# A change to a kernel

A Trainium2 kernel in Tile for eight cores. Each change is traced through the code before it is run; then its result is given, and at the end why.

## The reference

~~~python
import jax, jax.numpy as jnp
from jax import lax
import numpy as np
D_MODEL = 4096
BATCH = 1
SEQ = 256
DEPTH = 1
HEAD_DIM = 128
DILATED_GROUPS = ((128, 1), (512, 4), (2048, 16))
N_GROUPS = len(DILATED_GROUPS)
HEADS_PER_GROUP = D_MODEL // 512
N_HEADS = HEADS_PER_GROUP * N_GROUPS
QKV_WIDTH = N_HEADS * HEAD_DIM
ATTN_WIDTH = HEADS_PER_GROUP * HEAD_DIM
FOURIER_WIDTH = D_MODEL // 2
FOURIER_GROUPS = 8
FOURIER_GROUP_DIM = FOURIER_WIDTH // FOURIER_GROUPS
N_BRANCHES = 2
ROPE_THETA = 10000.0
NORM_EPS = 1e-6
NEG_INF = -1e30
IN_SPLITS = (QKV_WIDTH, QKV_WIDTH, QKV_WIDTH, ATTN_WIDTH, FOURIER_WIDTH, FOURIER_WIDTH, N_BRANCHES * D_MODEL)
IN_WIDTH = sum(IN_SPLITS)
kernel_name = "hybrid_dilated_attn_fnet_gated_block"
def rms_norm(x, gain):
    xf = x.astype(jnp.float32)
    y = xf * lax.rsqrt(jnp.mean(xf * xf, axis=-1, keepdims=True) + NORM_EPS)
    return (y * gain.astype(jnp.float32)).astype(x.dtype)
def rotary(t, positions):
    half = t.shape[-1] // 2
    inv_freq = ROPE_THETA ** (-jnp.arange(half, dtype=jnp.float32) * (2.0 / t.shape[-1]))
    ang = positions.astype(jnp.float32)[:, None] * inv_freq[None, :]
    cos = jnp.cos(ang)[None, :, None, :]
    sin = jnp.sin(ang)[None, :, None, :]
    t1, t2 = t[..., :half], t[..., half:]
    return jnp.concatenate([t1 * cos - t2 * sin, t2 * cos + t1 * sin], axis=-1)
def banded_attention(q, k, v, radius):
    n, L, h, dh = q.shape
    blk = radius
    nb = -(-L // blk)
    pad = nb * blk - L
    q = jnp.pad(q, ((0, 0), (0, pad), (0, 0), (0, 0))).reshape(n, nb, blk, h, dh)
    kv_pad = ((0, 0), (blk, pad + blk), (0, 0), (0, 0))
    k = jnp.pad(k, kv_pad).reshape(n, nb + 2, blk, h, dh)
    v = jnp.pad(v, kv_pad).reshape(n, nb + 2, blk, h, dh)
    def neighbours(t):
        return jnp.concatenate([t[:, :-2], t[:, 1:-1], t[:, 2:]], axis=2)
    kb, vb = neighbours(k), neighbours(v)
    s = jnp.einsum('nbqhd,nbkhd->nbhqk', q, kb) * (dh ** -0.5)
    qpos = jnp.arange(nb)[:, None] * blk + jnp.arange(blk)[None, :]
    kpos = (jnp.arange(nb)[:, None] - 1) * blk + jnp.arange(3 * blk)[None, :]
    rel = kpos[:, None, :] - qpos[:, :, None]
    valid = (jnp.abs(rel) <= radius) & (kpos[:, None, :] >= 0) & (kpos[:, None, :] < L)
    s = jnp.where(valid[None, :, None], s, NEG_INF)
    lse = jax.nn.logsumexp(s, axis=-1)
    p = jnp.exp(s - lse[..., None])
    o = jnp.einsum('nbhqk,nbkhd->nbqhd', p, vb).reshape(n, nb * blk, h, dh)[:, :L]
    lse = lse.transpose(0, 1, 3, 2).reshape(n, nb * blk, h)[:, :L]
    return o, lse
def dilated_attention(q, k, v, window, dilation):
    b, s, h, dh = q.shape
    sub = s // dilation
    def to_classes(t):
        return t.reshape(b, sub, dilation, h, dh).transpose(0, 2, 1, 3, 4).reshape(b * dilation, sub, h, dh)
    o, lse = banded_attention(to_classes(q), to_classes(k), to_classes(v), window // (2 * dilation))
    o = o.reshape(b, dilation, sub, h, dh).transpose(0, 2, 1, 3, 4).reshape(b, s, h, dh)
    lse = lse.reshape(b, dilation, sub, h).transpose(0, 2, 1, 3).reshape(b, s, h)
    return o, lse
def setup_float32(seed: int = 0) -> dict:
    key = jax.random.key(0)
    ks = jax.random.split(key, 9)
    f32 = jnp.float32
    x = jax.random.normal(ks[0], (BATCH, SEQ, D_MODEL), f32)
    norm_gain = 1.0 + 0.02 * jax.random.normal(ks[1], (DEPTH, D_MODEL), f32)
    w_in = jax.random.normal(ks[2], (DEPTH, D_MODEL, IN_WIDTH), f32) * D_MODEL ** -0.5
    gate_bias = 0.01 * jax.random.normal(ks[3], (DEPTH, N_BRANCHES * D_MODEL), f32)
    w_branch_attn = jax.random.normal(ks[4], (DEPTH, ATTN_WIDTH, D_MODEL), f32) * ATTN_WIDTH ** -0.5
    w_branch_fourier = jax.random.normal(ks[5], (DEPTH, FOURIER_WIDTH, D_MODEL), f32) * FOURIER_WIDTH ** -0.5
    w_out = jax.random.normal(ks[6], (DEPTH, D_MODEL, D_MODEL), f32) * D_MODEL ** -0.5
    final_norm_gain = 1.0 + 0.02 * jax.random.normal(ks[7], (D_MODEL,), f32)
    return {"x": x, "norm_gain": norm_gain, "w_in": w_in, "gate_bias": gate_bias,
            "w_branch_attn": w_branch_attn, "w_branch_fourier": w_branch_fourier,
            "w_out": w_out, "final_norm_gain": final_norm_gain}
def reference_float32(x, norm_gain, w_in, gate_bias, w_branch_attn, w_branch_fourier, w_out, final_norm_gain):
    b, s, _ = x.shape
    dtype = x.dtype
    positions = jnp.arange(s, dtype=jnp.int32)
    offsets = np.cumsum(IN_SPLITS)[:-1].tolist()
    for layer in range(DEPTH):
        h = rms_norm(x, norm_gain[layer])
        proj = h @ w_in[layer]
        q, k, v, z_attn, u_four, z_four, gates = jnp.split(proj, offsets, axis=-1)
        q = rotary(q.astype(jnp.float32).reshape(b, s, N_HEADS, HEAD_DIM), positions)
        k = rotary(k.astype(jnp.float32).reshape(b, s, N_HEADS, HEAD_DIM), positions)
        v = v.astype(jnp.float32).reshape(b, s, N_HEADS, HEAD_DIM)
        outs, lses = [], []
        for g, (window, dilation) in enumerate(DILATED_GROUPS):
            hs = slice(g * HEADS_PER_GROUP, (g + 1) * HEADS_PER_GROUP)
            o_g, lse_g = dilated_attention(q[:, :, hs], k[:, :, hs], v[:, :, hs], window, dilation)
            outs.append(o_g)
            lses.append(lse_g)
        outs = jnp.stack(outs, axis=0)
        alpha = jax.nn.softmax(jnp.stack(lses, axis=0), axis=0)
        o_attn = jnp.sum(alpha[..., None] * outs, axis=0).reshape(b, s, ATTN_WIDTH).astype(dtype)
        branch_attn = (o_attn * jax.nn.silu(z_attn)) @ w_branch_attn[layer]
        u = u_four.astype(jnp.float32).reshape(b, s, FOURIER_GROUPS, FOURIER_GROUP_DIM)
        y_four = jnp.fft.fft2(u, axes=(1, 3), norm="ortho").real.reshape(b, s, FOURIER_WIDTH).astype(dtype)
        branch_four = (y_four * jax.nn.silu(z_four)) @ w_branch_fourier[layer]
        gate_logits = gates + gate_bias[layer]
        g_attn, g_four = jnp.split(gate_logits, N_BRANCHES, axis=-1)
        mixed = jax.nn.sigmoid(g_attn) * branch_attn + jax.nn.sigmoid(g_four) * branch_four
        x = x + mixed @ w_out[layer]
    return rms_norm(x, final_norm_gain)
_drawn_inputs = setup_float32
def setup_float32(seed=0):
    import zlib
    import numpy as np
    out = dict(_drawn_inputs(seed))
    spreads = {}
    factors = {'norm_gain': 8.0, 'gate_bias': 41.931, 'final_norm_gain': 7.981}
    for name, (base, spread) in spreads.items():
        noise = np.random.default_rng([zlib.crc32(name.encode()), seed]).standard_normal(out[name].shape)
        drawn = base * np.exp(spread * noise) if base else spread * noise
        out[name] = __import__('jax').numpy.asarray(drawn.astype(out[name].dtype))
    for name, factor in factors.items():
        out[name] = (out[name] * factor).astype(out[name].dtype)
    return out
def setup_inputs():
    return {k: jnp.asarray(v).astype(jnp.bfloat16) for k, v in setup_float32(0).items()}
def reference(**inputs):
    out = reference_float32(**{k: v.astype(jnp.float32) for k, v in inputs.items()})
    return jax.tree.map(lambda v: v.astype(jnp.bfloat16), out)
~~~

## The kernel

This version passes the check below.

~~~python
import numpy as np
import ml_dtypes
import concourse.bass as bass
from concourse import mybir
from concourse.replica_groups import get_cc_xor_peer_info, get_hbm_peer
BF = mybir.dt.bfloat16
F16 = mybir.dt.float16
F32 = mybir.dt.float32
ALU = mybir.AluOpType
ACTF = mybir.ActivationFunctionType
PSUM = bass.MemoryType.PSUM
P = 128
S = 256
D = 4096
KT = D // P
WSUM = 4
CH = 2
PE = mybir.EngineType.PE
SP = mybir.EngineType.SP
DVE = mybir.EngineType.DVE
ACT = mybir.EngineType.Activation
POOL = mybir.EngineType.Pool
SCALE = 128 ** -0.5
EPS = 1e-6
GROUP = [list(range(8))]
def input_shard_spec():
    every = ("core_a", "core_b", "hbm")
    return {
        "w_branch_attn": (None, None, every),
        "w_branch_fourier": (None, None, every),
        "w_out": (None, None, every),
        "final_norm_gain": (every,),
    }
def _constants():
    pos = np.arange(S, dtype=np.float64)
    inv = 10000.0 ** (-np.arange(64) * 2.0 / 128.0)
    ang = pos[None, :] * inv[:, None]
    cos = np.concatenate([np.cos(ang), np.cos(ang)], 0)
    sin = np.concatenate([-np.sin(ang), np.sin(ang)], 0)
    rope = np.stack([cos, sin], 1)
    f = 2 * np.pi * np.outer(pos, pos) / S
    c, s = np.cos(f), np.sin(f)
    d1 = np.concatenate([c, s], 1) / 16.0
    dft = d1[0:P]
    d = pos[:, None] - pos[None, :]
    comb = np.stack([np.where(d[0:P, 0:16] % m == 0, 0.0, -1e30) for m in (4, 16)], 1)
    return {
        "rope": rope.reshape(P, 512).astype(np.float16),
        "dft": dft.astype(np.float16),
        "comb": comb.reshape(P, 32).astype(ml_dtypes.bfloat16),
    }
def kernel(tc, ins, outs):
    nc = tc.nc
    x = ins["x"][0]
    w_in = ins["w_in"][0]
    out = outs[0][0]
    const = {k: nc.inline_tensor(v, name="const_" + k) for k, v in _constants().items()}
    w_a = w_in[:, 0:6144].rearrange("(kt p) (t c) -> p kt t c", p=P, c=1024)
    w_b = w_in[:, 6144:10240].rearrange("(kt p) (t c) -> p kt t c", p=P, c=1024)
    w_uz = w_in[:, 10240:14336].rearrange("(kt p) (t c) -> p kt t c", p=P, c=2048)
    w_g = w_in[:, 14336:22528].rearrange("(kt p) (t c) -> p kt t c", p=P, c=4096)
    def rsqrt(ap):
        nc.scalar.activation(ap, ap, ACTF.Sqrt)
        nc.vector.reciprocal(ap, ap)
    def gather(dst, src):
        with tc.collective(replica_groups=GROUP, shared_outs=[dst], sems=1) as cc:
            cc.remote_dma_broadcast_einops(dst, src, remote_sem=cc.sems[0], repeat="R p f -> S p R f")
            cc.wait_inc(cc.sems[0], 16, acquire=[dst])
    with (
        tc.tile_pool(name="keep", bufs=1) as keep,
        tc.tile_pool(name="gw", bufs=3) as gpool,
        tc.tile_pool(name="work", bufs=2) as work,
        tc.tile_pool(name="ps", bufs=1, space=PSUM) as ps,
        tc.manual_schedule(engines={PE, SP, DVE, ACT}),
    ):
        def bank(b, shape, dtype=F32, name="ps"):
            return ps.tile(shape, dtype, name=f"{name}_b{b}", tag=f"{name}_b{b}", offset=2048 * b)
        gain32 = keep.tile([P, KT], F32, name="gain32")
        xh = keep.tile([P, KT, S], F16, name="xh")
        rope = keep.tile([P, 2, S], F32, name="rope")
        dft = keep.tile([P, 2, 512], F16, name="dft")
        mask = keep.tile([P, 1024], BF, name="mask")
        ident = keep.tile([P, P], F16, name="ident")
        gain_rows = keep.tile([KT, P], BF, name="gain_rows")
        gbias = gain_rows[0:8, :]
        hbias = keep.tile([P, 8], F32, name="hbias")
        fgain = keep.tile([P, 512], BF, name="fgain")
        xres = keep.tile([P, 2, 512], BF, name="xres")
        ones = keep.tile([P, P], BF, name="ones")
        rstd = keep.tile([P, 512], F32, name="rstd")
        rcol = keep.tile([P, 2], F32, name="rcol")
        rcol4 = keep.tile([P, 2], F32, name="rcol4")
        stage = keep.tile([P, 2, 5, S], F16, name="stage")
        full = keep.tile([P, 10, S], F16, name="full")
        usb = keep.tile([P, 2, S], F16, name="usb")
        silf = keep.tile([P, 512], F32, name="silf")
        sila = keep.tile([P, S], F32, name="sila")
        tg = keep.tile([P, 8, S], F32, name="tg")
        oa = keep.tile([P, S], BF, name="oa")
        yf = keep.tile([P, 512], BF, name="yf")
        oa_all = keep.tile([P, 8, S], BF, name="oa_all")
        yf_all = keep.tile([P, 8, 512], BF, name="yf_all")
        warm = work.tile([P, 512], BF, name="warm", tag="w2", bufs=5)
        xsum = keep.tile([P, 4, KT // 2, P], F16, name="xsum")
        pid = nc.sync.partition_id()
        odd = pid % 2
        pair = pid // 2
        nc.vector.memset(ident[:], 0.0)
        nc.vector.memset(warm[:], 0.0)
        nc.vector.memset(ones[:], 1.0)
        nc.gpsimd.dma_start(out=gain_rows[:], in_=ins["norm_gain"][0].rearrange("(kt p) -> kt p", p=P))
        nc.gpsimd.affine_select(
            out=ident[:], in_=ident[:], compare_op=ALU.not_equal, fill=1.0, base=0, pattern=[[-1, P]], channel_multiplier=1
        )
        wp = bank(7, [P, 512], name="warm")
        def warm_up(n):
            for i in range(n):
                nc.tensor.matmul(wp[:], lhsT=warm[:, 0:P], rhs=warm[:], start=True, stop=True)
        warm_up(5)
        gp = bank(6, [P, KT], name="gain")
        nc.tensor.matmul(gp[:], lhsT=gain_rows[:], rhs=ident[0:KT, 0:KT], start=True, stop=True)
        nc.vector.tensor_copy(gain32[:], gp[:])
        warm_up(2)
        gw = []
        def load_gate_unit(u):
            g = gpool.tile([P, KT, S], BF, name="gw", tag="gw")
            gw.append(g)
            for q in (0, 4, 1, 5, 2, 3, 6, 7) if u < 2 else range(8):
                nc.sync.dma_start(
                    out=g[:, q * 4:(q + 1) * 4, :],
                    in_=w_b[:, q * 4:(q + 1) * 4, bass.ds(odd * 2 + 1, 1), bass.ds(pair * S, S)].rearrange("p k t c -> p (k t) c") if u == 0
                    else w_uz[:, q * 4:(q + 1) * 4, 1, bass.ds(pid * S, S)] if u == 1
                    else w_g[:, q * 4:(q + 1) * 4, (u - 2) // 2, bass.ds(pid * 512 + (u - 2) % 2 * S, S)],
                )
        with (
            tc.tile_pool(name="w1", bufs=6) as w1pool,
            tc.tile_pool(name="xt", bufs=3) as xtpool,
        ):
            acc = xtpool.tile([P, 1024], F32, name="acc", bufs=1)
            rope16 = xtpool.tile([P, 2, S], F16, name="rope16", bufs=1)
            parts2 = xtpool.tile([P, 2, S], BF, name="parts2", bufs=1)
            pb = {b: bank(b, [P, 512], name="p1") for b in (0, 1, 2, 3, 5)}
            ssb = None
            comb = xtpool.tile([P, 32], BF, name="comb", bufs=1)
            jx = xtpool.tile([P, 1], BF, name="jx", bufs=1)
            def load_x(c, lo, hi, xt):
                nc.scalar.dma_start(out=xt[:, lo:hi, :], in_=x[:, (c * 4 + lo) * P:(c * 4 + hi) * P], transpose=True)
            def scale_x(c, xt):
                for j in range(4):
                    kt = c * 4 + j
                    nc.vector.tensor_scalar(
                        out=xh[:, kt, :], in0=xt[:, j, :], scalar1=gain32[:, kt:kt + 1], scalar2=None, op0=ALU.mult
                    )
                if c >= 4:
                    lo, hi = xh[:, (c - 4) * 4:(c - 3) * 4, :], xh[:, c * 4:(c + 1) * 4, :]
                    sums4 = [xsum[:, i, (c - 4) * 4:(c - 3) * 4, :] for i in range(4)]
                    for i, a, b in (
                        (0, lo[:, :, P:S], lo[:, :, 0:P]), (1, hi[:, :, P:S], sums4[0]),
                        (2, hi[:, :, P:S], lo[:, :, P:S]), (3, hi[:, :, 0:P], sums4[1]),
                    ):
                        nc.vector.tensor_tensor(out=sums4[i], in0=a, in1=b, op=ALU.subtract)
            def square_x(c, xt):
                sq = xtpool.tile([P, 1024], F32, name="sq", bufs=2)
                nc.scalar.activation(sq[:], xt[:].rearrange("p a b -> p (a b)"), ACTF.Square)
                if c == 0:
                    nc.gpsimd.tensor_copy(acc[:], sq[:])
                elif c == 7:
                    for n in (512, 256):
                        for a in (acc, sq):
                            nc.vector.tensor_tensor(out=a[:, 0:n], in0=a[:, 0:n], in1=a[:, n:2 * n], op=ALU.add)
                    nc.vector.tensor_tensor(out=acc[:, 0:256], in0=acc[:, 0:256], in1=sq[:, 0:256], op=ALU.add)
                else:
                    nc.gpsimd.tensor_tensor(out=acc[:], in0=acc[:], in1=sq[:], op=ALU.add)
            def use_x(c, xt):
                scale_x(c, xt)
                square_x(c, xt)
            xts = {}
            def fetch_x(c):
                xts[c] = xtpool.tile([P, 4, S], BF, name="xt")
                load_x(c, 0, 4, xts[c])
            def stats():
                ssb = bank(7, [P, 512], name="ss")
                nc.vector.tensor_copy(parts2[:, 0, :], acc[:, 0:256])
                nc.vector.tensor_tensor(out=parts2[:, 1, :], in0=acc[:, 0:256], in1=parts2[:, 0, :], op=ALU.subtract)
                for i in range(2):
                    nc.tensor.matmul(ssb[:, 0:256], lhsT=ones[:], rhs=parts2[:, i, :], start=i == 0, stop=i == 1, skip_group_check=True)
                for t in range(2):
                    for i in range(2):
                        nc.tensor.matmul(
                            ssb[:, 256 + t:257 + t], lhsT=parts2[:, i, t * P:(t + 1) * P], rhs=ones[:, 0:1],
                            start=False, stop=i == 1, skip_group_check=True,
                        )
                nc.vector.tensor_scalar(out=rstd[:, 0:256], in0=ssb[:, 0:256], scalar1=1.0 / D, scalar2=EPS, op0=ALU.mult, op1=ALU.add)
                nc.vector.tensor_scalar(out=rcol[:], in0=ssb[:, 256:258], scalar1=1.0 / D, scalar2=EPS, op0=ALU.mult, op1=ALU.add)
                rsqrt(rstd[:, 0:256])
                rsqrt(rcol[:])
                nc.vector.tensor_scalar(out=rcol4[:], in0=rcol[:], scalar1=0.25, scalar2=None, op0=ALU.mult)
                nc.vector.tensor_copy(rstd[:, 256:512], rstd[:, 0:256])
                for i in range(2):
                    nc.vector.tensor_tensor(out=rope[:, i, :], in0=rope16[:, i, :], in1=rstd[:, 0:256], op=ALU.mult)
            for c in range(KT // CH):
                if c == 0:
                    xts[0] = xtpool.tile([P, 4, S], BF, name="xt")
                    load_x(0, 0, 2, xts[0])
                    load_x(0, 2, 4, xts[0])
                    use_x(0, xts[0])
                elif c % 2 == 1 and 5 <= c <= 13:
                    use_x((c + 1) // 2, xts[(c + 1) // 2])
                    if c <= 11:
                        fetch_x((c + 3) // 2)
                w1 = w1pool.tile([P, CH, 1280], BF, name="w1")
                for j in range(CH):
                    kt = c * CH + j
                    nc.sync.dma_start(
                        out=w1[:, j, 0:768].rearrange("p (t c) -> p t c", c=S), in_=w_a[:, kt, bass.ds(odd * 3, 3), bass.ds(pair * S, S)]
                    )
                    if j == 0:
                        nc.sync.dma_start(
                            out=w1[:, :, 768:1024],
                            in_=w_b[:, kt:kt + CH, bass.ds(odd * 2, 1), bass.ds(pair * S, S)].rearrange("p k t c -> p (k t) c"),
                        )
                        nc.sync.dma_start(out=w1[:, :, 1024:1280], in_=w_uz[:, kt:kt + CH, 0, bass.ds(pid * S, S)])
                if c in (1, 3):
                    n = (c + 1) // 2
                    nc.scalar.copy(jx[:], w_last[:, 1, 0:1] if c == 1 else w_last[:, 1, 1024:1025])
                    if c == 1:
                        xts[n] = xtpool.tile([P, 4, S], BF, name="xt")
                        load_x(n, 0, 2, xts[n])
                        nc.scalar.copy(jx[:], w1[:, 1, 0:1])
                        load_x(n, 2, 4, xts[n])
                        scale_x(n, xts[n])
                    else:
                        fetch_x(n)
                        square_x(1, xts[1])
                        use_x(n, xts[n])
                if c == 4:
                    nc.scalar.copy(jx[:], w1[:, 0, 1024:1025])
                    fetch_x(3)
                w_last = w1
                if c == 12:
                    nc.sync.dma_start(out=comb[:], in_=const["comb"][:])
                    nc.gpsimd.tensor_copy(
                        mask[:, 512:1024].rearrange("p (g a b) -> p g a b", g=2, b=16),
                        comb[:].rearrange("p (g a b) -> p g a b", g=2, a=1).broadcast_to([P, 2, 16, 16]),
                    )
                    band = mask[:, 0:512].rearrange("p (t s) -> p t s", t=2)
                    nc.gpsimd.memset(band, 0.0)
                    for sign in (1, -1):
                        nc.gpsimd.affine_select(
                            out=band, in_=band, compare_op=ALU.is_ge, fill=-1e30, base=64,
                            pattern=[[sign * P, 2], [-sign, S]], channel_multiplier=sign,
                        )
                    nc.sync.dma_start(out=rope16[:], in_=const["rope"][:].rearrange("p (a b) -> p a b", a=2))
                for j in range(CH):
                    kt = c * CH + j
                    first, last = kt == 0, kt == KT - 1
                    for t in range(8):
                        off = t * P
                        b = t // 2
                        nc.tensor.matmul(
                            pb[b][:, (t % 2) * S:(t % 2 + 1) * S], lhsT=w1[:, j, off:off + P], rhs=xh[:, kt, :],
                            start=first and t % 2 == 0, stop=last and t % 2 == 1, skip_group_check=True,
                        )
                        if kt == 29 and t == 0:
                            stats()
                    for t in range(2):
                        nc.tensor.matmul(
                            pb[5][:, t * S:(t + 1) * S], lhsT=xh[:, kt, t * P:(t + 1) * P], rhs=w1[:, j, 1024:1280],
                            start=first and t == 0, stop=last and t == 1, skip_group_check=True,
                        )
            load_gate_unit(0)
            load_gate_unit(1)
            nc.sync.dma_start(out=dft[:, 0, :], in_=const["dft"][:])
            for t in range(2):
                nc.sync.dma_start(
                    out=gain_rows[t * 4:(t + 1) * 4, :],
                    in_=ins["gate_bias"][0].rearrange("(t c) -> t c", t=2)[t, bass.ds(pid * 512, 512)].rearrange("(m p) -> m p", p=P),
                )
        flat = stage[:].rearrange("p t b s -> p (t b s)")
        pt = flat[:, 0:6 * S].rearrange("p (j s) -> p j s", j=6)
        vtok = flat[:, 6 * S:9 * S].rearrange("p (j s) -> p j s", j=6)
        with tc.tile_pool(name="wb", bufs=1) as wb:
            w_bf = wb.tile([P, 16, 512], BF, name="w_bf")
            w_ba = wb.tile([P, 8, 512], BF, name="w_ba")
            w_o = [wb.tile([P, 16, 512], BF, name="w_o0")]
            for u in range(2, 6):
                load_gate_unit(u)
            for t in range(2):
                nc.sync.dma_start(out=xres[:, t, :], in_=x[t * P:(t + 1) * P, bass.ds(pid * 512, 512)])
            nc.sync.dma_start(out=fgain[:], in_=ins["final_norm_gain"][:].partition_broadcast(P))
            mix_all = gpool.tile([P, 2, 8, 512], BF, name="mix_all", tag="gw")
            def load(dst, src, c0):
                for c in range(0, dst.shape[1], 2):
                    nc.sync.dma_start(out=dst[:, c:c + 2, :], in_=src.rearrange("(kt p) n -> p kt n", p=P)[:, c0 + c:c0 + c + 2, :])
            load(w_bf, ins["w_branch_fourier"][0], 0)
            load(w_ba, ins["w_branch_attn"][0], 0)
            load(w_o[0], ins["w_out"][0], 0)
            H = KT // 2
            wsum = {}
            wsum[0, 0], wsum[0, 1], wsum[0, 2] = (
                ap.rearrange("p a b -> p (a b)").bitcast(F16).rearrange("p (k c) -> p k c", c=P)
                for ap in (yf_all[:, 0:4, :], yf_all[:, 4:8, :], tg[:, 0:4, :])
            )
            def weight_sum(u, i, half=None):
                g = gw[u]
                a11, a12, a21, a22 = g[:, 0:H, 0:P], g[:, H:KT, 0:P], g[:, 0:H, P:S], g[:, H:KT, P:S]
                if i == 3:
                    for eng, k0, k1 in {0: ((nc.vector, 0, H),), 1: ((nc.gpsimd, 0, H // 2), (nc.vector, H // 2, H))}.get(u, ((nc.gpsimd, 0, H),)):
                        eng.tensor_tensor(out=a21[:, k0:k1], in0=a11[:, k0:k1], in1=a21[:, k0:k1], op=ALU.subtract)
                    return
                if u > 0 and half != 1:
                    wsum[u, i] = wb.tile([P, H, P], F16, name="wsum", tag="wsum", bufs=WSUM)[:]
                t = wsum[u, i]
                x0, x1, op = (
                    (a21, a22, ALU.add), (wsum.get((u, 0)), a11, ALU.subtract), (a12, wsum.get((u, 1)), ALU.subtract),
                )[i]
                part = slice(0, H) if half is None else slice(half * H // 2, (half + 1) * H // 2)
                nc.vector.tensor_tensor(out=t[:, part], in0=x0[:, part], in1=x1[:, part], op=op)
            ready = []
            def gate_sums():
                u, px, py = ready.pop(0)
                e = work.tile([P, 4, P], F32, name="e", tag="w2", bufs=5)
                if u == 0:
                    gn = None
                    quarter = [stage[:, i // 2, 4, i % 2 * P:(i % 2 + 1) * P] for i in range(4)]
                else:
                    gn = silf if u == 1 else work.tile([P, 512], F32, name="gn", tag="w2", bufs=5)
                    quarter = [gn[:, i * P:(i + 1) * P] for i in range(4)]
                nc.scalar.copy(e[:, 0, :], px[:, 0, :])
                for o, i0, i1 in (
                    (e[:, 1, :], e[:, 0, :], px[:, 1, :]), (quarter[0], e[:, 0, :], py[:, 0, :]),
                    (e[:, 2, :], e[:, 1, :], px[:, 2, :]), (e[:, 3, :], e[:, 1, :], py[:, 1, :]),
                    (quarter[1], e[:, 2, :], px[:, 3, :]), (quarter[3], e[:, 2, :], py[:, 1, :]),
                    (quarter[2], e[:, 3, :], py[:, 2, :]),
                ):
                    nc.vector.tensor_tensor(out=o, in0=i0, in1=i1, op=ALU.add)
                if u > 0:
                    nc.vector.tensor_tensor(out=gn[:], in0=gn[:], in1=rstd[:], op=ALU.mult)
                return u, gn
            def gate_out(u, gn):
                for m in range(2):
                    mm = 2 * (u - 2) + m
                    nc.scalar.activation(tg[:, mm, :], gn[:, m * S:(m + 1) * S], ACTF.Tanh, bias=hbias[:, mm:mm + 1], scale=0.5)
            def gate_steps():
                for u in range(6):
                    g = gw[u]
                    px = bank((6, 5, 6, 5, 6, 1)[u], [P, 4, P], name=f"g{u}x")
                    py = bank((7, 4, 7, 4, 7, 3)[u], [P, 3, P], name=f"g{u}y")
                    a11, a12, a21, a22 = g[:, 0:H, 0:P], g[:, H:KT, 0:P], g[:, 0:H, P:S], g[:, H:KT, P:S]
                    products = (
                        (px, 0, a11, xh[:, 0:H, 0:P]), (py, 0, a12, xh[:, H:KT, 0:P]), (py, 2, a22, xsum[:, 3]),
                        (px, 2, (u, 0), xsum[:, 0]), (px, 1, (u, 1), xsum[:, 1]), (px, 3, (u, 2), xh[:, H:KT, P:S]),
                        (py, 1, a21, xsum[:, 2]),
                    )
                    order = [(n, range(q * 4, q * 4 + 4)) for n in range(7) for q in range(4)]
                    if u < 2:
                        order = [order[i] for i in (0, 1, 4, 5, 8, 9, 2, 3, 6, 10, 7, 11)] + order[12:]
                    for n, kts in order:
                        acc_bank, slot, w, xs = products[n]
                        w = wsum[w] if isinstance(w, tuple) else w
                        for kt in kts:
                            nc.tensor.matmul(
                                acc_bank[:, slot, :], lhsT=w[:, kt, :], rhs=xs[:, kt, :],
                                start=n < 2 and kt == 0, stop=n >= 5 and kt == H - 1, skip_group_check=True,
                            )
                            if n == 6 and kt == H - 1:
                                ready.append((u, px, py))
                            if kt % 4 == 3:
                                yield
            steps = gate_steps()
            def gates(n):
                for _ in range(n):
                    next(steps, None)
            def two(ap):
                return ap.rearrange("p (a b) -> p a b", a=2)
            turned = []
            def rotary_in(b):
                sw = work.tile([P, 512], F32, name="sw", tag="w2", bufs=5)
                t1 = work.tile([P, 512], F32, name="t1", tag="w2", bufs=5)
                nc.scalar.copy(sw[0:64, :], pb[b][64:128, :])
                nc.scalar.copy(sw[64:128, :], pb[b][0:64, :])
                nc.vector.tensor_tensor(out=two(t1[:]), in0=two(pb[b][:]), in1=rope[:, 0:1, :].broadcast_to([P, 2, S]), op=ALU.mult)
                nc.gpsimd.tensor_tensor(out=two(sw[:]), in0=two(sw[:]), in1=rope[:, 1:2, :].broadcast_to([P, 2, S]), op=ALU.mult)
                turned.append((b, sw, t1))
            def rotary_out():
                b, sw, t1 = turned.pop(0)
                nc.vector.tensor_tensor(out=stage[:, :, b, :], in0=two(t1[:]), in1=two(sw[:]), op=ALU.add)
            for i in range(3):
                weight_sum(0, i, 0)
            gates(4)
            rotary_in(0)
            for t in range(2):
                nc.scalar.activation(usb[:, t, :], pb[5][:, t * S:(t + 1) * S], ACTF.Copy, scale=rcol[:, t:t + 1])
            for i in range(3):
                weight_sum(0, i, 1)
            weight_sum(0, 3)
            rotary_in(1)
            rotary_out()
            rotary_in(2)
            rotary_out()
            for half in range(2):
                for i in range(3):
                    weight_sum(1, i, half)
            weight_sum(1, 3)
            rotary_out()
            nc.scalar.copy(stage[:, :, 3, :], two(pb[3][:]))
            for odd_k, sign in ((0, 1.0), (1, -1.0)):
                nc.scalar.activation(dft[:, 1, odd_k:512:2], dft[:, 0, odd_k:512:2], ACTF.Copy, scale=sign)
            gates(24)
            gate_sums()
            with tc.collective(replica_groups=GROUP, shared_outs=[full[:]], sems=1, alternate_barrier_sems=True) as cc:
                for arm in tc.SwitchCoreId([POOL], n=128):
                    me = arm.logical % 2
                    peer = get_hbm_peer(arm.pa)
                    mine = full[:, me * 5:me * 5 + 5, :]
                    cc.remote_dma(
                        mine, stage[:, 1 - me, :, :], remote_sem=cc.sems[0],
                        pid=peer.peer_pid, routing_id=peer.peer_routing_id, dma_engine_mask=peer.peer_dma_mask & 0x00FF,
                    )
                    cc.remote_dma(
                        mine, stage[:, me, :, :], remote_sem=cc.sems[0],
                        pid=arm.pa.pnc, routing_id=arm.pa.rid, dma_engine_mask=0xFF00,
                    )
                cc.wait_inc(cc.sems[0], 16, acquire=[full[:]])
            gates(16)
            weight_sum(2, 0)
            weight_sum(2, 3)
            gates(8)
            weight_sum(2, 1)
            weight_sum(2, 2)
            gates(4)
            gate_sums()
            gates(14)
            gb = bank(3, [P, 8], name="gb")
            nc.tensor.matmul(gb[:], lhsT=gbias, rhs=ident[0:8, 0:8], start=True, stop=True)
            pq = work.tile([P, 2, S], F16, name="pq", bufs=1)
            for ct in range(2):
                fp = bank((0, 1)[ct], [P, S], name="fp")
                for st in range(2):
                    for k0, k1, d0 in ((0, 129, 0), (129, 256, S + 1)):
                        nc.tensor.matmul(
                            fp[:, k0:k1], lhsT=usb[:, st, ct * P:(ct + 1) * P], rhs=dft[:, st, d0:d0 + k1 - k0],
                            start=st == 0 and k0 == 0, stop=st == 1 and k0 > 0, skip_group_check=True,
                        )
                nc.scalar.activation(pq[:, ct, :], fp[:], ACTF.Copy, scale=0.25)
            th = work.tile([P, 512], F32, name="th", tag="w2", bufs=5)
            nc.scalar.activation(th[:], silf[:], ACTF.Tanh, scale=0.5)
            nc.vector.scalar_tensor_tensor(out=silf[:], in0=th[:], scalar=1.0, in1=silf[:], op0=ALU.add, op1=ALU.mult)
            weight_sum(3, 0)
            weight_sum(3, 3)
            gates(8)
            yt = bank(2, [P, 2, S], name="yt")
            for c2 in range(2):
                for h, (k0, k1) in enumerate(((0, 129), (129, 256))):
                    for ct in range(2):
                        nc.tensor.matmul(
                            yt[:, c2, k0:k1], lhsT=dft[:, ct, h * S + c2 * P:h * S + (c2 + 1) * P], rhs=pq[:, ct, k0:k1],
                            start=c2 == 0 and h == 0 and ct == 0, stop=c2 == 1 and h == 1 and ct == 1, skip_group_check=True,
                        )
            even = work.tile([P, 2, S], F32, name="even", tag="w2", bufs=5)
            full_y = work.tile([P, 2, S], F32, name="full_y", tag="w2", bufs=5)
            nc.scalar.copy(even[:, :, 0:129], yt[:, :, 0:129])
            nc.scalar.copy(full_y[:, :, 0:129:128], yt[:, :, 0:129:128])
            nc.vector.tensor_tensor(out=full_y[:, :, 1:128], in0=even[:, :, 1:128], in1=yt[:, :, 129:256], op=ALU.subtract)
            nc.vector.tensor_tensor(out=full_y[:, :, 255:128:-1], in0=even[:, :, 1:128], in1=yt[:, :, 129:256], op=ALU.add)
            nc.vector.tensor_tensor(out=yf[:], in0=full_y[:].rearrange("p a b -> p (a b)"), in1=silf[:], op=ALU.mult)
            gather(yf_all[:], yf[:])
            nc.vector.tensor_scalar(out=hbias[:], in0=gb[:], scalar1=0.5, scalar2=None, op0=ALU.mult)
            weight_sum(3, 1)
            weight_sum(3, 2)
            gates(8)
            unit1 = gate_sums()
            weight_sum(4, 0)
            weight_sum(4, 3)
            gates(18)
            vt = bank(3, [P, 6, P], F16, name="vt")
            for g in range(3):
                for t in range(2):
                    nc.tensor.transpose(vt[:, g * 2 + t, :], full[:, (3, 4, 8)[g], t * P:(t + 1) * P], ident[:])
            for t in range(2):
                by_half = [v.rearrange("p (g t) c -> p t g c", t=2)[:, t] for v in (vtok, vt[:])]
                nc.scalar.activation(by_half[0], by_half[1], ACTF.Copy, scale=rcol4[:, t:t + 1])
            scs = []
            for t in range(2):
                if t == 1:
                    gates(6)
                sc = bank((0, 2)[t], [P, 768], name="sc")
                for g in range(3):
                    nc.tensor.matmul(
                        sc[:, g * S:(g + 1) * S], lhsT=full[:, g, t * P:(t + 1) * P], rhs=full[:, 5 + g, :],
                        start=g != 1, stop=g != 0, skip_group_check=True,
                    )
                scs.append(sc)
            pns = []
            for t in range(2):
                sm = work.tile([P, 768], F32, name="sm", tag="w3", bufs=2)
                mx = work.tile([P, 4], F32, name="mx")
                pn = work.tile([P, 768], F16, name="pn")
                nc.vector.tensor_tensor_reduce(
                    out=sm[:, 0:S], in0=scs[t][:, 0:S], in1=mask[:, t * S:(t + 1) * S], scale=1.0, scalar=-3e38,
                    op0=ALU.add, op1=ALU.max, accum_out=mx[:, 3:4],
                )
                nc.vector.tensor_tensor_reduce(
                    out=sm[:, S:768], in0=scs[t][:, S:768], in1=mask[:, 512:1024],
                    scale=1.0, scalar=mx[:, 3:4], op0=ALU.add, op1=ALU.max, accum_out=mx[:, 0:1],
                )
                nc.vector.tensor_scalar(out=mx[:, 1:2], in0=mx[:, 0:1], scalar1=-SCALE, scalar2=None, op0=ALU.mult)
                nc.scalar.activation(sm[:], sm[:], ACTF.Exp, bias=mx[:, 1:2], scale=SCALE, accum_out=mx[:, 2:3])
                weight_sum(4, 1 + t)
                nc.vector.reciprocal(mx[:, 3:4], mx[:, 2:3])
                nc.scalar.activation(pn[:], sm[:], ACTF.Copy, scale=mx[:, 3:4])
                pns.append(pn)
            th2 = work.tile([P, 512], F32, name="th2", tag="w2", bufs=5)
            nc.vector.tensor_tensor(out=th2[:, 256:512], in0=full[:, 9, :], in1=rstd[:, 0:256], op=ALU.mult)
            nc.scalar.activation(th2[:, 0:256], th2[:, 256:512], ACTF.Tanh, scale=0.5)
            gates(10)
            unit2 = gate_sums()
            nc.vector.scalar_tensor_tensor(out=sila[:], in0=th2[:, 0:256], scalar=1.0, in1=th2[:, 256:512], op0=ALU.add, op1=ALU.mult)
            with tc.collective(replica_groups=GROUP, shared_outs=[oa_all[:], mix_all[:]], sems=3) as cc:
                def send(dst, src, n):
                    cc.remote_dma_broadcast_einops(dst, src, remote_sem=cc.sems[n], repeat="R p f -> S p R f")
                def arrive(dst, n):
                    cc.wait_inc(cc.sems[n], 16, acquire=[dst])
                w_o.append(gpool.tile([P, 16, 512], BF, name="w_o1", tag="gw"))
                for i in (0, 3, 1, 2):
                    weight_sum(5, i)
                gates(12)
                for t in range(2):
                    tr = bank((0, 2)[t], [P, 6, P], F16, name="tr")
                    for j in range(6):
                        nc.tensor.transpose(tr[:, j, :], pns[t][:, j * P:(j + 1) * P], ident[:])
                    nc.scalar.copy(pt[:, :, t * P:(t + 1) * P], tr[:])
                    gates(6)
                gate_out(*unit1)
                gate_out(*unit2)
                ot = bank(0, [P, S], name="ot")
                for j in range(6):
                    nc.tensor.matmul(ot[:], lhsT=vtok[:, j, :], rhs=pt[:, j, :], start=j == 0, stop=j == 5)
                nc.vector.tensor_tensor(out=oa[:], in0=ot[:], in1=sila[:], op=ALU.mult)
                send(oa_all[:], oa[:], 0)
                arrive(oa_all[:], 0)
                gates(8)
                gate_out(*gate_sums())
                gates(4 * KT)
                gate_out(*gate_sums())
                for h in range(2):
                    hs = slice(h * P, (h + 1) * P)
                    pa = [bank(b, [P, 2, P], name="pa") for b in ((0, 5), (2, 1))[h]]
                    pf = bank((6, 7)[h], [P, 4, P], name="pf")
                    for kt in range(16):
                        for m in range(4):
                            nc.tensor.matmul(
                                pf[:, m, :], lhsT=w_bf[:, kt, m * P:(m + 1) * P],
                                rhs=yf_all[:, kt // 2, (kt % 2) * S + h * P:(kt % 2) * S + (h + 1) * P],
                                start=kt == 0 and m == 0, stop=kt == 15 and m == 3, skip_group_check=True,
                            )
                    m1 = work.tile([P, 4, P], F32, name="m1", tag="w2", bufs=5)
                    mix = keep.tile([P, 4, P], BF, name=f"mix{h}")
                    nc.vector.scalar_tensor_tensor(out=m1[:], in0=tg[:, 4:8, hs], scalar=1.0, in1=pf[:], op0=ALU.add, op1=ALU.mult)
                    for n in range(2):
                        ms = slice(2 * n, 2 * n + 2)
                        for kt in range(8):
                            for m in range(2):
                                nc.tensor.matmul(
                                    pa[n][:, m, :], lhsT=w_ba[:, kt, (2 * n + m) * P:(2 * n + m + 1) * P], rhs=oa_all[:, kt, hs],
                                    start=kt == 0 and m == 0, stop=kt == 7 and m == 1, skip_group_check=True,
                                )
                        m2 = work.tile([P, 2, P], F32, name="m2", tag="w2", bufs=5)
                        nc.vector.scalar_tensor_tensor(out=m2[:], in0=tg[:, ms, hs], scalar=1.0, in1=pa[n][:], op0=ALU.add, op1=ALU.mult)
                        nc.vector.tensor_tensor(out=mix[:, ms], in0=m1[:, ms], in1=m2[:], op=ALU.add)
                    send(mix_all[:, h], mix[:].rearrange("p a b -> p (a b)"), 1 + h)
                    if h == 0:
                        nc.gpsimd.tensor_scalar(out=w_o[1][:, :, 0:1], in0=mix[:, 3, 0:16].rearrange("p (a b) -> p a b", b=1), scalar1=0.0, scalar2=None, op0=ALU.mult)
                        load(w_o[1], ins["w_out"][0], 16)
                    arrive(mix_all[:, h], 1 + h)
            CUTS = ((0, 256), (256, 384), (384, 512))
            def project(b, h, c0, c1, residual=False):
                po = bank(b, [P, c1 - c0], name="po")
                if residual:
                    nc.tensor.matmul(po[:], lhsT=ident[:], rhs=xres[:, h, c0:c1], start=True, stop=False)
                for kt in range(KT):
                    nc.tensor.matmul(
                        po[:], lhsT=mix_all[:, h, kt // 4, (kt % 4) * P:(kt % 4 + 1) * P], rhs=w_o[kt // 16][:, kt % 16, c0:c1],
                        start=kt == 0 and not residual, stop=kt == KT - 1,
                    )
                return po
            def columns(po, h, c0, c1, ss, residual=False):
                n = c1 - c0
                ys = keep.tile([P, n], BF, name=f"ys{h}_{c0}")
                jk = work.tile([P, 512], F32, name="jk", tag="w2", bufs=5)
                y = po[:]
                if not residual:
                    yr = work.tile([P, 512], F32, name="yr", tag="w2", bufs=5)
                    y = yr[:, 0:n]
                    nc.vector.tensor_tensor(out=y, in0=po[:], in1=xres[:, h, c0:c1], op=ALU.add)
                nc.vector.tensor_tensor(out=ys[:], in0=y, in1=fgain[:, c0:c1], op=ALU.mult)
                nc.scalar.activation(jk[:, 0:n], y, ACTF.Square, accum_out=ss)
                return ys
            def deliver(sent, ss, k, y_all, sums):
                with tc.collective(replica_groups=GROUP, shared_outs=[y_all, sums], sems=1, alternate_barrier_sems=True) as cc:
                    for arm in tc.SwitchCoreId([POOL], n=128):
                        rank = arm.logical % 8
                        first = get_cc_xor_peer_info(arm.logical, rank)
                        sends = [(y_all[:, rank, c0:c1], ys[:]) for ys, c0, c1 in sent] + [(sums[:, rank * k:(rank + 1) * k], ss[:])]
                        for dst, src in sends:
                            cc.remote_dma(
                                dst, src, remote_sem=cc.sems[0],
                                pid=first.peer_pid, routing_id=first.peer_routing_id, dma_engine_mask=first.peer_dma_mask,
                            )
                        if rank == 0:
                            cc.wait_inc(cc.sems[0], (k + 1) * (4 * 16 + 4 * 8), acquire=[y_all, sums])
            def norm(h, sums):
                tot = keep.tile([P, 2], F32, name=f"tot{h}")
                nc.vector.reduce_sum(tot[:, 0:1], sums, axis=mybir.AxisListType.X)
                nc.scalar.activation(tot[:, 1:2], tot[:, 0:1], ACTF.Abs_reciprocal_sqrt, bias=eps, scale=1.0 / D)
                return tot
            def store(h, tot, y_all, pieces):
                flat = y_all.rearrange("p a b -> p (a b)")
                for c0, c1 in pieces:
                    y = flat[:, c0:c1]
                    nc.vector.tensor_scalar(out=y, in0=y, scalar1=tot[:, 1:2], scalar2=None, op0=ALU.mult)
                    nc.sync.dma_start(out=out[h * P:(h + 1) * P, c0:c1], in_=y)
            rank = nc.partition_id()
            eps = keep.tile([P, 2], F32, name="eps")
            nc.vector.memset(eps[:], EPS)
            nc.scalar.activation(eps[:, 1:2], eps[:, 0:1], ACTF.Abs_reciprocal_sqrt)
            eps = eps[:, 0:1]
            sums = [keep.tile([P, 8 * (1, len(CUTS))[h]], F32, name=f"sums{h}") for h in range(2)]
            y_both = gpool.tile([P, 2, 8, 512], BF, name="y_both", tag="gw")
            y_first, y_second = y_both[:, 0], y_both[:, 1]
            ss = [keep.tile([P, k], F32, name=f"ss{h}") for h, k in enumerate((1, len(CUTS)))]
            sent = [(columns(project(4, 0, 0, 512), 0, 0, 512, ss[0][:]), 0, 512)]
            deliver(sent, ss[0], 1, y_first, sums[0][:])
            parts = [(project((5, 3, 6, 7)[i], 1, c0, c1, residual=c1 == 512), c0, c1) for i, (c0, c1) in enumerate(CUTS)]
            sent = []
            for i, (po, c0, c1) in enumerate(parts):
                sent.append((columns(po, 1, c0, c1, ss[1][:, i:i + 1], residual=c1 == 512), c0, c1))
                if i == 0:
                    with tc.If(rank == 0):
                        tot = norm(0, sums[0][:])
                        store(0, tot, y_first, ((0, 512), (512, 1536)))
            deliver(sent, ss[1], len(CUTS), y_second, sums[1][:])
            with tc.If(rank == 0):
                store(0, tot, y_first, ((1536, 2560), (2560, 4096)))
                store(1, norm(1, sums[1][:]), y_second, ((0, 592), (592, 1536), (1536, 2560), (2560, 4096)))
~~~

## The check

Each version is built for the chip and then run in the instruction-level simulator with its race detector on. The run must end, and the outputs must be finite and agree with the reference within bounds. A version can fail by a data race, a semaphore race, a deadlock, NaN or inf, wrong values, a read of memory that it has not written, or a refusal by the build. The simulator fills memory that was never written with NaN and refuses most reads of bytes that still belong to an earlier tile. Tile gives a tile its slot at its first write; tiles of one tag take their slots in the order in which the code first writes them, while other ready work may be reordered; a deadlock over slots is found when the kernel is built.

## Change 1, to the kernel above

~~~diff
--- before.py
+++ after.py
@@ -305,7 +305,7 @@
                 g = gw[u]
                 a11, a12, a21, a22 = g[:, 0:H, 0:P], g[:, H:KT, 0:P], g[:, 0:H, P:S], g[:, H:KT, P:S]
                 if i == 3:
-                    for eng, k0, k1 in {0: ((nc.vector, 0, H),), 1: ((nc.gpsimd, 0, H // 2), (nc.vector, H // 2, H))}.get(u, ((nc.gpsimd, 0, H),)):
+                    for eng, k0, k1 in {0: ((nc.gpsimd, 0, H // 2), (nc.gpsimd, H // 2, H)), 1: ((nc.gpsimd, 0, H // 2), (nc.vector, H // 2, H))}.get(u, ((nc.gpsimd, 0, H),)):
                         eng.tensor_tensor(out=a21[:, k0:k1], in0=a11[:, k0:k1], in1=a21[:, k0:k1], op=ALU.subtract)
                     return
                 if u > 0 and half != 1:
@@ -387,20 +387,21 @@
                 nc.vector.tensor_tensor(out=stage[:, :, b, :], in0=two(t1[:]), in1=two(sw[:]), op=ALU.add)
             for i in range(3):
                 weight_sum(0, i, 0)
+            weight_sum(0, 3)
             gates(4)
             rotary_in(0)
             for t in range(2):
                 nc.scalar.activation(usb[:, t, :], pb[5][:, t * S:(t + 1) * S], ACTF.Copy, scale=rcol[:, t:t + 1])
             for i in range(3):
                 weight_sum(0, i, 1)
-            weight_sum(0, 3)
             rotary_in(1)
             rotary_out()
             rotary_in(2)
             rotary_out()
             for half in range(2):
-                for i in range(3):
+                for i in range(2):
                     weight_sum(1, i, half)
+            weight_sum(1, 2)
             weight_sum(1, 3)
             rotary_out()
             nc.scalar.copy(stage[:, :, 3, :], two(pb[3][:]))
~~~

### Trace

1. The diff, in order.
   - Hunk 1 changes the engine table of `weight_sum(u, 3)`. For `u == 0` the in-place subtract on `a21` goes from one `nc.vector` instruction over k 0..16 to two `nc.gpsimd` instructions over 0..8 and 8..16. Buffers: `gw[0]` (tag `gw`), no PSUM.
   - Hunk 2a moves `weight_sum(0, 3)` from after the second half of the unit 0 sums to before `gates(4)`, right after the first half.
   - Hunk 2b shortens unit 1's half loop to i in 0, 1 and adds an undivided `weight_sum(1, 2)`. Buffers: tag `wsum`, `gw[1]`.

2. Operand legality on the new engine. `eng.tensor_tensor(out=a21[:, k0:k1], in0=a11[:, k0:k1], in1=a21[:, k0:k1], op=ALU.subtract)` uses `gw[0]`, which is BF16 in SBUF, shape [128, 8, 128] per call. The Trainium skill's PSUM page bars GpSimd from PSUM only, and nothing here is in PSUM. Units 2 to 5 already run this form on `nc.gpsimd`. Output and second input coincide exactly, element for element. The engine change is legal.

3. Unit 1, hunk 2b. Is `wsum[1, 2]` allocated, and in what order?
   - half 0: `weight_sum(1, 0, 0)` and `weight_sum(1, 1, 0)` allocate `wsum[1, 0]` and `wsum[1, 1]`; half 1 fills k 8..16 of each without allocating.
   - `weight_sum(1, 2)` has `half=None`, so `u > 0 and half != 1` holds and it allocates the third tile of four (`WSUM = 4`). `part` is 0..16, computed as `a12 - wsum[1, 1]`, whose 16 slices are all written by then.
   - `weight_sum(1, 3)` overwrites unit 1's `a21` only afterwards, and i = 2 does not read `a21`.
   Same values, same first-write order: this hunk closes.

4. Unit 0, hunk 2a: does anything still need the old `a21` after the moved call? H = 16, and `part` for half 1 is `slice(8, 16)`. The new order is:
   - `weight_sum(0, 0, 0)`: `wsum[0, 0][0:8] = a21[0:8] + a22[0:8]`, old `a21`.
   - `weight_sum(0, 1, 0)` and `weight_sum(0, 2, 0)`: k 0..8, correct.
   - `weight_sum(0, 3)`: two instructions, k 0..8 and k 8..16, each `a21 := a11 - a21`.
   - `gates(4)`, `rotary_in(0)`, the `usb` copies.
   - `weight_sum(0, 0, 1)`: `x0 = a21`, `x1 = a22`, k 8..16.
   The last read names `g[:, 0:H, P:S]`, the very bytes the second Pool instruction wrote.

5. Could the read see the old bytes anyway? Tile records the Pool write and the later Vector read of one tile as a read-after-write in code order, so the Vector instruction waits. Every schedule gives the new value, and no race arises.

6. Arithmetic for k 8..16.
   - `wsum[0, 0]`: wanted a21 + a22, obtained a11 - a21 + a22.
   - `wsum[0, 1]`: wanted a21 + a22 - a11, obtained a22 - a21.
   - `wsum[0, 2]`: wanted a12 - a21 - a22 + a11, obtained a12 - a22 + a21.
   All are finite.

7. Are those slices consumed? In `gate_steps`, products 3, 4 and 5 take `(u, 0)`, `(u, 1)`, `(u, 2)` with q 0..3, so k 8..15 feed `px` slots 2, 1 and 3. `gate_sums()` builds the quarters of `stage[:, :, 4]` from them. Slot 1 enters through `e[:, 1, :]`, which feeds quarters 1, 2 and 3. Does the error cancel? In quarter 1, slots 1, 2 and 3 add. The change a11 - 2·a21 in slot 2 is multiplied by `xsum[:, 0]`, that in slot 1 by `xsum[:, 1]`, and its negative in slot 3 by `xh[:, H:KT, P:S]`. With `xsum[:, 1]` = hi_P − lo_P + lo_0 and `xsum[:, 0]` = lo_P − lo_0, the three sum to zero, so quarter 1 survives.

8. Quarters 2 and 3 do not survive: they take slot 1 without 3, and quarter 3 adds slot 2. Quarter 3's error is (a11 − 2·a21)·(`xsum[:, 0]` + `xsum[:, 1]`) = (a11 − 2·a21)·hi_P over half of k. Quarter 2's uses `xsum[:, 1]` alone. Product 6, `a21` with `xsum[:, 2]`, wants a11 − a21 and gets it, so it offers no compensation.

9. Reach of the error. Unit 0 loads `w_b` index `odd * 2 + 1`: v of group 1 on even cores and z_attn on odd cores. Half the channels are affected on every head, by an amount comparable to the projection itself. They pass through `vtok` and `sila` into `oa` and then `mix`.

10. Waiting cycles: Pool waits for the first-half Vector reads and the weights' DMA, and Vector later waits for Pool. Pool's earlier work depends on nothing later on Vector, so no cycle shows. The forecast is finite but wrong outputs, certain on every schedule, from the half-1 sum reading an already replaced `a21`.

Verdict before the run: it gives wrong values (chance of passing: 3 in 100).

### Result

The version gave wrong values.

~~~text
AssertionError: relative error 8.397157e-01 > 2e-2
assert 0.839715671853856 < 0.02
~~~

## Trying a fix

Step 4 found the fault: `weight_sum(0, 3)` ahead of the half-1 sums. The relative error 8.397157e-01 against 2e-2 fits it. Only k 8..16 must wait, so the repair defers that Pool piece and leaves the k 0..8 piece early.

~~~diff
--- before.py
+++ after.py
@@ -306,5 +306,6 @@
                 a11, a12, a21, a22 = g[:, 0:H, 0:P], g[:, H:KT, 0:P], g[:, 0:H, P:S], g[:, H:KT, P:S]
                 if i == 3:
-                    for eng, k0, k1 in {0: ((nc.gpsimd, 0, H // 2), (nc.gpsimd, H // 2, H)), 1: ((nc.gpsimd, 0, H // 2), (nc.vector, H // 2, H))}.get(u, ((nc.gpsimd, 0, H),)):
+                    pieces = {0: ((nc.gpsimd, 0, H // 2), (nc.gpsimd, H // 2, H)), 1: ((nc.gpsimd, 0, H // 2), (nc.vector, H // 2, H))}.get(u, ((nc.gpsimd, 0, H),))
+                    for eng, k0, k1 in pieces[slice(half, None if half is None else half + 1)]:
                         eng.tensor_tensor(out=a21[:, k0:k1], in0=a11[:, k0:k1], in1=a21[:, k0:k1], op=ALU.subtract)
                     return
@@ -388,5 +389,5 @@
             for i in range(3):
                 weight_sum(0, i, 0)
-            weight_sum(0, 3)
+            weight_sum(0, 3, 0)
             gates(4)
             rotary_in(0)
@@ -395,4 +396,5 @@
             for i in range(3):
                 weight_sum(0, i, 1)
+            weight_sum(0, 3, 1)
             rotary_in(1)
             rotary_out()
~~~

Each half's sums now read old `a21` before that half is replaced, and product 6 reads it only after both pieces. `weight_sum(u, 3)` with `half=None` still runs every piece for units 1 to 5. No tile or byte is added. A second fault could hide in Pool's new place among the rotary products, but each Pool piece waits only on earlier Vector reads and DMAs, so a cycle is unlikely. Chance of passing: 93 in 100.

The patched version passed the check.

The pass confirms that the fault is cured; the patched version was not run on a chip. No order beyond the data's need is added. Both Pool pieces of unit 0's subtract are kept, and the k 0..8 piece stays ahead of `gates(4)`; what is given up is the early place of the k 8..16 piece. The hunk on unit 1's sums passed only together with the rest, so no run tested it alone.

## Why change 1 failed

The rule comes from the code: `a21` is updated in place, so its last reader as a raw block must precede the update of the same k-slices. Before the change one Vector subtract stood after both halves of the unit 0 sums, and that place in the code protected them. Tile keeps whichever order is written. A chip executing the failing program would compute the same wrong sums.

The trace in hindsight. Step 4 decided it by listing k 8..16 in code order; steps 6 to 8 recount correctly, including the cancellation in quarter 1. Step 9 is false in "Half the channels are affected on every head": unit 0's 256 columns are two heads of 128, and quarters 2 and 3 are both token halves of `stage[:, 1, 4]`. So all 128 channels of the second head of each pair are wrong and the first head is clean: 4 of 8 heads. The cause is unaffected. The result settles the end-to-end size; step 9 estimated only the error in the projection. The trace named no second fault, and the unit 1 sums of step 3 stand unchanged in the patched version.

To carry over. When an in-place update is moved between half-sized passes, run both halves in code order and check that every reader of the raw block for the updated slices comes first; automatic ordering keeps the written order and so preserves such a mistake.
